# A change to a kernel

A Trainium2 kernel in Tile for eight cores. Each change is traced through the code before it is run; then its result is given, and at the end why.

## The inputs

From the reference program:

~~~python
D_MODEL = 1024
BATCH = 1
SEQ = 512
DEPTH = 2
N_MIXERS = 2
N_CONV = (DEPTH + 1) // 2
N_ATTN = DEPTH // 2
CONV_WIDTH = 31
N_HEADS = 16
HEAD_DIM = D_MODEL // N_HEADS
BLOCK_Q = 128
PEER_HEADS = 8
PEER_DQ = 256
PEER_DQH = PEER_DQ // 2
N_KEYS = 128
N_EXPERTS = N_KEYS * N_KEYS
PEER_TOPK = 16
PEER_CHUNK = 128
ADA_CHUNKS = 6
EPS = 1e-6
kernel_name = 'hybrid_conv_stickbreak_peer_adaln'
_drawn_inputs = setup_float32
def setup_float32(seed: int = 0) -> dict:
    key = jax.random.key(0)
    ks = jax.random.split(key, 24)
    D = D_MODEL
    n = jax.random.normal
    f = jnp.float32
    inv = D ** -0.5
    return {
        'x': n(ks[0], (BATCH, SEQ, D), f),
        'c': n(ks[1], (BATCH, D), f),
        'ada_w': n(ks[2], (DEPTH, D, ADA_CHUNKS * D), f) * (0.5 * inv),
        'ada_b': n(ks[3], (DEPTH, ADA_CHUNKS * D), f) * 0.01,
        'norm_mix_g': 1.0 + 0.02 * n(ks[4], (DEPTH, D), f),
        'norm_ffn_g': 1.0 + 0.02 * n(ks[5], (DEPTH, D), f),
        'cv_w_in': n(ks[6], (N_CONV, D, 2 * D), f) * inv,
        'cv_b_in': n(ks[7], (N_CONV, 2 * D), f) * 0.01,
        'cv_w_dw': n(ks[8], (N_CONV, CONV_WIDTH, D), f) * CONV_WIDTH ** -0.5,
        'cv_b_dw': n(ks[9], (N_CONV, D), f) * 0.01,
        'cv_ln_g': 1.0 + 0.02 * n(ks[10], (N_CONV, D), f),
        'cv_ln_b': n(ks[11], (N_CONV, D), f) * 0.01,
        'cv_w_out': n(ks[12], (N_CONV, D, D), f) * inv,
        'cv_b_out': n(ks[13], (N_CONV, D), f) * 0.01,
        'sb_w_qkv': n(ks[14], (N_ATTN, D, 3 * N_HEADS * HEAD_DIM), f) * inv,
        'sb_w_o': n(ks[15], (N_ATTN, N_HEADS * HEAD_DIM, D), f) * (N_HEADS * HEAD_DIM) ** -0.5,
        'pk_w_q': n(ks[16], (DEPTH, D, PEER_HEADS * PEER_DQ), f) * inv,
        'pk_keys': n(ks[17], (DEPTH, PEER_HEADS, 2, N_KEYS, PEER_DQH), f) * PEER_DQH ** -0.5,
        'pk_u': n(ks[18], (DEPTH, N_EXPERTS, D), f) * inv,
        'pk_v': n(ks[19], (DEPTH, N_EXPERTS, D), f),
        'final_g': 1.0 + 0.02 * n(ks[20], (D,), f),
    }
def setup_float32(seed=0):
    import zlib
    import numpy as np
    out = dict(_drawn_inputs(seed))
    spreads = {}
    factors = {'norm_mix_g': 2.736,
     'cv_b_in': 4.221,
     'cv_b_dw': 3.205,
     'cv_ln_g': 2.922,
     'cv_ln_b': 4.126,
     'cv_b_out': 3.014,
     'final_g': 2.939}
    for name, (base, spread) in spreads.items():
        noise = np.random.default_rng([zlib.crc32(name.encode()), seed]).standard_normal(out[name].shape)
        drawn = base * np.exp(spread * noise) if base else spread * noise
        out[name] = __import__('jax').numpy.asarray(drawn.astype(out[name].dtype))
    for name, factor in factors.items():
        out[name] = (out[name] * factor).astype(out[name].dtype)
    return out
def setup_inputs():
    return {k: jnp.asarray(v).astype(jnp.bfloat16) for k, v in setup_float32(0).items()}
~~~

## The kernel

This version passes the check below. Parts that the changes do not touch are left out, as marked.

~~~python
from concourse import mybir
import concourse.bass as bass
BF = mybir.dt.bfloat16
F16 = mybir.dt.float16
F32 = mybir.dt.float32
I32 = mybir.dt.int32
ALU = mybir.AluOpType
ACTF = mybir.ActivationFunctionType
AX = mybir.AxisListType
ET = mybir.EngineType
S8 = ("core_a", "core_b", "hbm")
GROUPS = [list(range(8))]
EPS = 1e-6
NEG = -3.0e38
SYNC = mybir.DependencyInfo(mybir.DependencyClass.Sync, mybir.DependencyReason.DATA)
def input_shard_spec():
    return {
        "c": (None, S8),
        "ada_w": (None, S8, None),
        "cv_w_dw": (None, None, S8),
        "cv_b_dw": (None, S8),
        "pk_w_q": (None, None, S8),
        "pk_keys": (None, S8, None, None, None),
# ... lines 24 to 26 left out
def kernel(tc, ins, outs):
    nc = tc.nc
    out = outs[0]
    V, A, P, T, SP = nc.vector, nc.scalar, nc.gpsimd, nc.tensor, nc.sync
    pid = SP.partition_id()
    with (
        tc.sbuf_pool(name="c", bufs=1) as cp,
        tc.sbuf_pool(name="big", bufs=1) as big,
        tc.psum_pool(name="psum", bufs=8) as pp,
    ):
        def psum(dt=F32, n=None):
            return pp.tile([128, n or (512 if dt == F32 else 1024)], dt, name="ps", tag="ps")
        def exchange(dst, src, **kw):
            with tc.collective(replica_groups=GROUPS, shared_outs=[dst], sems=1) as cc:
                inc = cc.remote_dma_broadcast_einops(dst, src, remote_sem=cc.sems[0], **kw)
                cc.wait_inc(cc.sems[0], inc, acquire=[dst], expected_ns=2500)
        def reduce_exchange(dst, src, pattern):
            with tc.collective(replica_groups=GROUPS, shared_ins=[src], shared_outs=[dst], sems=1) as cc:
                inc = cc.remote_dma_broadcast_einops(dst, src, remote_sem=cc.sems[0], reduce=pattern, op=ALU.add)
                cc.wait_inc(cc.sems[0], inc, acquire=[dst], acquire_for_writing=[src], expected_ns=2500)
        def bc(ap, shape, axis):
            return ap.unsqueeze(axis).to_broadcast(shape)
        flight = []
        def load(out_, in_, depth=2):
            i = SP.dma_start(out=out_, in_=in_)
            if len(flight) >= depth:
                tc.add_manual_dep(i.ins, flight[-depth].ins.name, SYNC, reason="bound the loads in flight")
            flight.append(i)
            return i
        vg = cp.tile([32, 128], BF, name="vg")
        vr = cp.tile([34, 128], BF, name="vr")
        vw = cp.tile([32, 128], BF, name="vw")
        cT = cp.tile([128, 1], BF, name="cT")
# ... lines 60 to 70 stand in the diff
            A.dma_start(out=vg[16:32, :], in_=ins["norm_ffn_g"].rearrange("l (r q) -> (l r) q", q=128))
        ada = [big.tile([128, 6144], BF, name=f"ada{l}", offset=81920 + 12288 * l) for l in range(2)]
        def load_ada(l, *parts):
            for i in parts:
                load(ada[l][:, 1024 * i:1024 * i + 1024], ins["ada_w"][l, :, 1024 * i:1024 * i + 1024], depth=3)
# ... lines 76 to 92 stand in the diff
        def load_wo(m, src):
            wo[m] = big.tile([128, 8, 1024], BF, name=f"wo{m}", offset=65536)
            for k in range(8):
                load(wo[m][:, k, :], src[128 * k:128 * k + 128, :], depth=2 if m else 3)
# ... lines 97 to 105 stand in the diff
                load(nat[l, a][:], ins["pk_u"][l, 128 * a:128 * a + 128, :], depth=2 if l else 3)
        def load_v(l):
            for a in range(16):
# ... lines 109 to 115 stand in the diff
        load_routing(0)
        load_u(0, *range(5, 16))
        load_ada(1, *range(6))
        onesf = cp.tile([128, 128], F32, name="onesf")
        P.memset(onesf[:], 1.0)
        id16 = cp.tile([128, 128], F16, name="id16")
        P.affine_select(out=id16[:], in_=onesf[:], pattern=[[-1, 128]], compare_op=ALU.is_equal, fill=0.0, base=0, channel_multiplier=1)
        idb = cp.tile([128, 128], BF, name="idb")
        V.tensor_copy(idb[:], id16[:])
        mean16 = cp.tile([128, 128], F16, name="mean16")
# ... lines 126 to 131 stand in the diff
        va = cp.tile([128, 128], F32, name="va")
        vc = cp.tile([128, 34], F32, name="vc")
        vwc = cp.tile([128, 32], F32, name="vwc")
        gmix = [va[:, 8 * l:8 * l + 8] for l in range(2)]
        gffn = [va[:, 16 + 8 * l:24 + 8 * l] for l in range(2)]
        lng, lnb, bout, fing = vc[:, 0:8], vc[:, 8:16], vc[:, 16:24], vc[:, 24:32]
        bin0, bin1, wdw, bdw = vc[:, 32:33], vc[:, 33:34], vwc[:, 0:31], vwc[:, 31:32]
        SH = [128, 8, 32]
        def flat(ap):
            return ap.rearrange("p a b -> p (a b)")
        def rsqrt(y, v, n):
            t = cp.tile([128, n], F32, name=f"nt{n}", tag=f"nt{n}", bufs=2)
            w = cp.tile([128, n], F32, name=f"nw{n}", tag=f"nw{n}", bufs=2)
            V.tensor_scalar(out=y.bitcast(I32), in0=v.bitcast(I32), scalar1=-0.5, scalar2=1597463007.0, op0=ALU.mult, op1=ALU.add)
            V.tensor_tensor(out=t[:], in0=y, in1=y, op=ALU.mult)
            V.tensor_scalar(out=y, in0=y, scalar1=0.37480021, scalar2=None, op0=ALU.mult)
            V.tensor_tensor(out=t[:], in0=t[:], in1=v, op=ALU.mult)
            V.scalar_tensor_tensor(out=w[:], in0=t[:], scalar=-3.337006270686025, in1=t[:], op0=ALU.add, op1=ALU.mult)
            V.scalar_tensor_tensor(out=y, in0=w[:], scalar=5.005098142192727, in1=y, op0=ALU.add, op1=ALU.mult)
        M = [None, None]
        msums = {}
        def mod_sums(l, j0, j1, i0=None, i1=None):
            i0, i1 = (j0, j1) if i0 is None else (i0, i1)
            pm = psum()
            if (l, j0) not in msums:
                msums[l, j0] = cp.tile([128, 8 * (j1 - j0)], F32, name=f"ms{l}{j0}")
            for b in range(8 * i0, 8 * i1):
                T.matmul(pm[:, b:b + 1], ada[l][:, 128 * b:128 * b + 128], ca[:], start=b == 8 * i0, stop=True, skip_group_check=True)
            (V.tensor_copy if j0 else A.copy)(msums[l, j0][:, 8 * (i0 - j0):8 * (i1 - j0)], pm[:, 8 * i0:8 * i1])
# ... lines 161 to 164 left out
        def mod_use(l, j0, j1):
            mg = msums[l, j0]
            if j0 == 0:
                M[l] = cp.tile([128, 6, 8], F32, name=f"m{l}")
            m = M[l][:, j0:j1, :]
            V.tensor_reduce(out=flat(m), in_=mg[:].rearrange("p r j -> p j r"), axis=AX.X, op=ALU.add)
            V.tensor_tensor(out=flat(m), in0=flat(m), in1=va[:, 32 + 48 * l + 8 * j0:32 + 48 * l + 8 * j1], op=ALU.add)
            for (j, g) in ((1, gmix[l]), (4, gffn[l])):
                if j0 <= j < j1:
                    V.scalar_tensor_tensor(out=M[l][:, j, :], in0=M[l][:, j, :], scalar=1.0, in1=g, op0=ALU.add, op1=ALU.mult)
        def mod(l, name):
            return M[l][:, ("b1", "a1", "g1", "b2", "a2", "g2").index(name), :]
        kT = {}
        def transpose_keys(l):
            kT[l] = cp.tile([128, 2, 128], BF, name="kT")
            ps = psum(BF)
            for c in range(2):
                T.transpose(ps[:, 128 * c:128 * c + 128], kn[l][:, c, :], idb[:])
            V.tensor_copy(flat(kT[l][:]), ps[:, 0:256])
        def transpose_u(l, *tiles):
            for a in tiles:
                UT[l, a] = big.tile([128, 1024], BF, name=f"UT{l}{a}", offset=(RB if l else RA) + 2048 * a)
                ps = psum(BF)
                for c in range(8):
# ... lines 189 to 202 stand in the diff
        xa = [cp.tile(SH, F32, name=f"xa{h}") for h in range(2)]
        hall = [None, None]
        def residual(h, pz, g, j0, j1, square=None):
            n = j1 - j0
            d = cp.tile([128, 8, 32], F32, name=f"dres{h}")
            V.tensor_tensor(out=d[:, j0:j1, :], in0=pz[:, 0:32 * n].rearrange("p (a b) -> p a b", b=32), in1=bc(g[:, j0:j1], [128, n, 32], 2), op=ALU.mult)
            V.tensor_tensor(out=xres[h][:, j0:j1, :], in0=xres[h][:, j0:j1, :], in1=d[:, j0:j1, :], op=ALU.add)
            if square is A:
                A.activation(flat(sqx[h][:, j0:j1, :]), flat(xres[h][:, j0:j1, :]), ACTF.Square)
            else:
                V.tensor_tensor(out=sqx[h][:, j0:j1, :], in0=xres[h][:, j0:j1, :], in1=xres[h][:, j0:j1, :], op=ALU.mult)
        def project_residual(h, src, w, g1, square=None):
            pj = psum()
            for j in range(8):
# ... lines 217 to 227 stand in the diff
            t = cp.tile([128, 8, 256], F16, name=f"hall{h}")
            exchange(t[:], flat(hm[:]), repeat="R p f -> S p R f")
            v = t[:].rearrange("p r (c t) -> p r c t", t=32)
# ... lines 231 to 281 stand in the diff
            if k0 == 0:
                dw[h] = psum()
            pc = dw[h]
            for k in range(k0, k1):
                T.matmul(pc[:, 0:256], diag[:, k, :], u[:, 256 * h + 2 + k:256 * h + 258 + k], start=k == 0, stop=k == 30)
            if k1 < 31:
                return
            cvs = cp.tile([128, 256], F16, name=f"cvs{h}")
            A.activation(cvs[:], pc[:, 0:256], ACTF.Identity, bias=bdw)
            cvr[h] = cp.tile(SH, F16, name=f"cvr{h}")
            exchange(cvr[h][:], cvs[:].rearrange("p (s t) -> p s t", t=32), rearrange="R p S f -> S p R f")
        xsT = {}
        def conv_residual_in(h):
            ps = psum(BF)
            xsT[h] = ps
            for k in range(8):
                T.transpose(ps[:, 32 * k:32 * k + 32], xs[h][:, 128 * k:128 * k + 128], idb[0:32, 0:32])
        def conv_residual_add(h):
            ps = xsT[h]
            V.tensor_tensor(out=xres[h][:], in0=ps[:, 0:256].rearrange("p (a b) -> p a b", b=32), in1=bc(gb[:], SH, 2), op=ALU.add)
        xc, yh = {}, {}
        def conv_ln_mean(h):
            pmu = psum()
            for k in range(8):
                T.matmul(pmu[:, 0:32], mean16[:], cvr[h][:, k, :], start=k == 0, stop=k == 7)
            xc[h] = xa[h]
            V.tensor_tensor(out=xc[h][:], in0=cvr[h][:], in1=bc(pmu[:, 0:32], SH, 1), op=ALU.subtract)
# ... lines 309 to 315 stand in the diff
            ysg = cp.tile(SH, F32, name=f"dres{h}")
            A.activation(flat(ysg[:]), flat(xc[h][:]), ACTF.Sigmoid)
            yh[h] = cp.tile(SH, F16, name=f"hm{h}")
            V.tensor_tensor(out=yh[h][:], in0=xc[h][:], in1=ysg[:], op=ALU.mult)
        iota7 = cp.tile([128, 128], I32, name="iota7")
        code = cp.tile([128, 2, 69], I32, name="code")
        iotan = cp.tile([128, 128, 16], F16, name="iotan")
        nones = cp.tile([128, 128], F16, name="nones")
        ntri = cp.tile([128, 128], F16, name="ntri")
        cmask = cp.tile([128, 128], F16, name="cmask")
        nmask = cp.tile([128, 128], F16, name="nmask")
        def late_constants():
            P.iota(iota7[:], pattern=[[1, 128]], base=0, channel_multiplier=0)
            P.iota(code[:, :, 0:32], pattern=[[0, 2], [16, 2], [1, 16]], base=0, channel_multiplier=0)
            P.iota(code[:, :, 32:47], pattern=[[0, 2], [16, 3], [1, 5]], base=32, channel_multiplier=0)
            P.iota(code[:, :, 47:69], pattern=[[0, 2], [16, 11], [1, 2]], base=80, channel_multiplier=0)
            for g in range(4):
                P.iota(iotan[:, 32 * g:32 * g + 32, :], pattern=[[1, 32], [0, 16]], base=32 * g, channel_multiplier=0, allow_small_or_imprecise_dtypes=True)
            P.memset(nones[:], -1.0)
            P.affine_select(out=ntri[:], in_=nones[:], pattern=[[-1, 128]], compare_op=ALU.is_ge, fill=0.0, base=0, channel_multiplier=1)
            P.affine_select(out=cmask[:], in_=onesf[:], pattern=[[1, 128]], compare_op=ALU.is_gt, fill=0.0, base=0, channel_multiplier=-1)
            P.tensor_scalar(out=nmask[:], in0=cmask[:], scalar1=1.0, scalar2=60000.0, op0=ALU.subtract, op1=ALU.mult)
        sk, tops, best, rt, RT, onehot, act, gr, yr = {}, {}, {}, {}, {}, {}, {}, {}, {}
        def scores(l, h, fill):
            pq = psum()
            for c in range(2):
                for k in range(8):
                    T.matmul(pq[:, 256 * c:256 * c + 256], wq[l][:, k, 128 * c:128 * c + 128], hall[h](k), start=k == 0, stop=k == 7)
            qT = cp.tile([128, 2, 256], F16, name=f"qT{h}")
            A.copy(flat(qT[:]), pq[:])
            fill()
            sk[h] = cp.tile([128, 4, 128], F32, name=f"sk{h}")
            pss = psum()
            for i in range(2):
                for c in range(2):
                    T.matmul(pss[:, 256 * i + 128 * c:256 * i + 128 * c + 128], qT[:, c, 128 * i:128 * i + 128], kT[l][:, c, :], start=True, stop=True)
# ... lines 352 to 354 left out
        def choose(l, h):
# ... lines 356 to 364 left out
            for (i0, ni, nj, s0) in ((0, 2, 16, 0), (2, 3, 5, 32), (5, 11, 2, 47)):
                shp = [128, 2, ni, nj]
                V.tensor_tensor(
                    out=cand[:, :, s0:s0 + ni * nj].rearrange("p h (i j) -> p h i j", j=nj),
                    in0=bc(tops[:, :, 0, i0:i0 + ni], shp, 3), in1=bc(tops[:, :, 1, 0:nj], shp, 2), op=ALU.add)
# ... lines 370 to 383 left out
            V.tensor_tensor(out=df[:], in0=best[:], in1=best[:, :, 0:1].to_broadcast([128, 2, 16]), op=ALU.subtract)
            ex = cp.tile([128, 2, 16], F32, name=f"ex{h}")
            A.activation(flat(ex[:]), flat(df[:]), ACTF.Exp)
            rk = cp.tile([128, 2, 32], I32, name=f"rk{h}")
            bi = flat(best[:]).bitcast(I32)
# ... lines 389 to 396 left out
            for c in range(2):
                V.tensor_tensor(out=ohr[c][:], in0=ohr[c][:], in1=bc(tif[:, :, c, :], shp, 3), op=ALU.mult)
            zs = cp.tile([128, 2], F32, name=f"zs{h}")
            V.tensor_reduce(out=zs[:], in_=ex[:], axis=AX.X, op=ALU.add)
            for c in range(2):
                with nc.allow_low_precision(reason="sum of one nonzero integer below 128"):
                    V.tensor_reduce(out=rt[h][:, 1 + c, :].rearrange("p (h k) -> p h k", k=16), in_=ohr[c][:].rearrange("p h r k -> p h k r"), axis=AX.X, op=ALU.add)
            rz = cp.tile([128, 2], F32, name=f"rz{h}")
            V.reciprocal(rz[:], zs[:])
            V.tensor_tensor(out=rt[h][:, 0, :].rearrange("p (a b) -> p a b", b=16), in0=ex[:], in1=bc(rz[:], [128, 2, 16], 2), op=ALU.mult)
        def send_choices(l, h):
            pr = psum(F16)
            for v in range(3):
                for i in range(2):
                    T.transpose(pr[0:16, 0:768].rearrange("p (s v t) -> p s v t", v=3, t=32)[:, 4 * i:4 * i + 4, v, :], rt[h][:, v, 16 * i:16 * i + 16], id16[:])
            rs16 = cp.tile([16, 8, 96], F16, name="rs16")
            V.tensor_copy(flat(rs16[:]), pr[0:16, 0:768])
            RT[h] = cp.tile([128, 96], F16, name=f"RT{h}")
            exchange(RT[h][:], rs16[:], rearrange="R k S f -> S (R k) f")
        def onehots(l, h):
            gate, i1v, i2v = RT[h][:, 0:32], RT[h][:, 32:64], RT[h][:, 64:96]
            i1i = cp.tile([128, 2, 32], I32, name="i1i")
            ob = [cp.tile([128, 128, 16], F16, name="ob", tag="ob", bufs=2) for _ in range(2)]
# ... lines 420 to 431 left out
            V.tensor_tensor(out=olo[:], in0=olo[:], in1=bc(gate, [128, 8, 32], 1), op=ALU.mult)
            for p in range(2):
                if p:
                    V.tensor_tensor(out=ob[p][:], in0=iotan[:], in1=bc(i2v[:, 16:32], shp, 1), op=ALU.is_equal)
                oa = cp.tile(shp, F16, name="oa", tag="oa", bufs=2)
# ... lines 437 to 441 left out
        def gates(l, h, p):
            ob, oa = onehot[h, p]
# ... lines 444 to 462 left out
        def weigh(l, h):
            for a in range(0, 16, 2):
                for b in range(2):
                    av = act[h][:, a + b, :].rearrange("p (s q t) -> p s q t", q=2, t=16)
                    V.tensor_tensor(out=av, in0=av, in1=gr[h][:, :, :, a + b, :].rearrange("p q s t -> p s q t"), op=ALU.mult)
        def expert_out(l, h, j, n, last):
            yp = yr[h, "out"] if (h, "out") in yr else None
            if yp is None:
                yp = cp.tile([128, 8, 4, 32], F16, name="yp", tag=f"yp{h}", bufs=1 + h)
                yr[h, "out"], yr[h, "j0"] = yp, j
            j0 = yr[h, "j0"]
            pv = psum()
            for b in range(n):
                for a in range(16):
                    T.matmul(pv[:, 256 * b:256 * b + 256], vt[l, a][:, 128 * (j + b):128 * (j + b) + 128], act[h][:, a, :], start=a == 0, stop=a == 15)
            eng = A.copy if j in ((0, 2, 6) if h == 0 else (2, 3, 6, 7)) else V.tensor_copy
            if l == 0:
                eng(yp[:, :, j - j0:j - j0 + n, :].rearrange("p s j t -> p j s t"), pv[:, 0:256 * n].rearrange("p (j s t) -> p j s t", s=8, t=32))
            else:
                for b in range(n):
                    dst = yp[:, :, j - j0 + b, :]
                    y = pv[:, 256 * b:256 * b + 256].rearrange("p (s t) -> p s t", t=32)
                    g2 = mod(1, "g2")[:, j + b:j + b + 1]
                    if eng == A.copy:
                        A.mul(dst, y, g2)
                    else:
                        V.tensor_scalar(out=dst, in0=y, scalar1=g2, scalar2=None, op0=ALU.mult)
            if last:
# ... lines 491 to 493 left out
                if summed:
                    t = cp.tile([128, 32 * m], F16, name=f"yq{h}", tag=f"yq{h}", bufs=2)
                    reduce_exchange(t[:], src, "R p S f -> S p f")
                else:
                    t = cp.tile([128, 8, 32 * m], F16, name=f"yr{h}", tag=f"yr{h}", bufs=2)
# ... lines 499 to 501 left out
        def reduce_out(l, h, j0):
            t, m, summed = yr[h, "in", j0]
            pz = t
            if not summed:
                pz = psum()
                for r in range(8):
                    T.matmul(pz[:, 0:32 * m], id16[:], t[:, r, :], start=r == 0, stop=r == 7)
            residual(h, pz, mod(l, "g2"), j0, j0 + m)
        qk, vv, zt, spt, et = {}, {}, {}, {}, {}
        wqkv = cp.tile([128, 8, 384], BF, name="wqkv")
        attn_off = [98304]
        def attn_tile(cols, name):
            t = big.tile([128, cols], F16, name=name, offset=attn_off[0])
            attn_off[0] += 2 * cols
            return t
        def attn_qkv(h):
            pq = psum()
            for s in range(2):
                for k in range(8):
                    T.matmul(pq[:, 256 * s:256 * s + 256], wqkv[:, k, 128 * s:128 * s + 128], hall[h](k), start=k == 0, stop=k == 7)
            qk[h] = attn_tile(512, f"qk{h}")
            A.mul(qk[h][:, 0:256], pq[:, 0:256], 0.125)
            V.tensor_copy(qk[h][:, 256:512], pq[:, 256:512])
            pv = psum()
            for k in range(8):
                T.matmul(pv[:, 0:256], wqkv[:, k, 256:384], hall[h](k), start=k == 0, stop=k == 7)
            vT = cp.tile([128, 256], F16, name="vT")
            A.copy(vT[:], pv[:, 0:256])
            pt = psum(F16)
            for i in range(2):
                T.transpose(pt[:, 128 * i:128 * i + 128], vT[:, 128 * i:128 * i + 128], id16[:])
# ... lines 533 to 537 left out
        def attn_scores(h, hd):
            lo = 64 * hd
            for b, bl in enumerate(blocks(h)):
                z = psum()
                zt[h, hd, b] = z
                w = bl[-1][1] + bl[-1][2]
                for (s, c0, n, t0) in bl:
                    T.matmul(z[:, c0:c0 + n], qk[s // 2][lo:lo + 64, 256 + 128 * (s % 2):384 + 128 * (s % 2)], qk[h][lo:lo + 64, t0:t0 + n], start=c0 == 0, stop=True, skip_group_check=True)
                sp = attn_tile(w, f"sp{h}{hd}{b}")
                spt[h, hd, b] = sp
                A.activation(sp[:], z[:, 0:w], ACTF.Softplus)
                if w == 384:
                    dg = sp[:].rearrange("p (a b) -> p a b", b=128)[:, 0:3:2, :]
                    V.tensor_tensor(out=dg, in0=dg, in1=bc(cmask[:], [128, 2, 128], 1), op=ALU.mult)
        def attn_sums(h, hd):
            flatb = [(b, x) for b, bl in enumerate(blocks(h)) for x in bl]
            for n1, (b, (s, c0, n, t0)) in enumerate(flatb):
                z = zt[h, hd, b]
                own = s >= 2 * h
                if own:
                    T.matmul(z[:, c0:c0 + 128], id16[:], nmask[:], start=False, stop=False, skip_group_check=True)
                for (b2, (s2, c2, n2, t2)) in flatb[n1:]:
                    T.matmul(z[:, c0 + t2 - t0:c0 + n], (ntri if s2 == s else nones)[:], spt[h, hd, b2][:, c2:c2 + n2], start=False, stop=s2 == 2 * h + 1, skip_group_check=True)
            for b, bl in enumerate(blocks(h)):
# ... lines 562 to 564 left out
                A.activation(e[:], zt[h, hd, b][:, 0:w], ACTF.Exp)
        orr = {}
        def attn_values(h):
            oT = cp.tile([128, 256], F16, name=f"cvs{h}")
            for hd in range(2):
                lo = 64 * hd
                po = psum()
                flatb = [(b, x) for b, bl in enumerate(blocks(h)) for x in bl]
                for n1, (b, (s, c0, n, t0)) in enumerate(flatb):
                    T.matmul(po[lo:lo + 64, t0:256], vv[s // 2][:, 128 * (s % 2) + lo:128 * (s % 2) + lo + 64], et[h, hd, b][:, c0:c0 + n], start=n1 == 0, stop=n1 == len(flatb) - 1, skip_group_check=True)
                V.tensor_copy(oT[lo:lo + 64, :], po[lo:lo + 64, 0:256])
            orr[h] = cp.tile(SH, F16, name=f"cvr{h}")
            exchange(orr[h][:], oT[:].rearrange("p (s t) -> p s t", t=32), rearrange="R p S f -> S p R f")
        pfin = {}
# ... lines 579 to 588 stand in the diff
            for j in range(4):
                SP.dma_start(out=fgt[32 * j:32 * j + 32, :, :], in_=ins["final_g"][:].rearrange("(q j p) -> j q p", j=4, p=128)[j].unsqueeze(0).to_broadcast([32, 2, 128]))
        def output_begin(h):
            for q in range(2):
                pfin[h, q] = psum()
                T.matmul(pfin[h, q][:, 0:128], flat(xres[h][:, 4 * q:4 * q + 4, :]), idf[:], start=True, stop=False, skip_group_check=True)
        def output_add(h, j0):
            t, m, summed = yr[h, "in", j0]
            q, lo = j0 // 4, 32 * (j0 % 4)
            dst = pfin[h, q][lo:lo + 32 * m, 0:128]
            for r in range(1 if summed else 8):
                T.matmul(dst, t[:] if summed else t[:, r, :], id16[:], start=False, stop=True, skip_group_check=True)
        fss = {}
        def output_squares(h, q):
            if q == 0:
                fss[h] = cp.tile([128, 2], F32, name=f"fss{h}")
            sq = cp.tile([128, 128], F32, name=f"fsq{h}", tag="junkf", bufs=1)
            A.activation(sq[:], pfin[h, q][:, 0:128], ACTF.Square, accum_out=fss[h][:, q:q + 1])
        def output(h):
            pm = psum()
            for q in range(2):
                T.matmul(pm[:, 0:1], flat(same[:]), fss[h][:, q:q + 1], start=q == 0, stop=q == 1)
            ve = cp.tile([128, 1], F32, name=f"fve{h}")
            V.tensor_scalar(out=ve[:], in0=pm[:, 0:1], scalar1=EPS, scalar2=None, op0=ALU.add)
            rs = cp.tile([128, 1], F32, name=f"frs{h}")
            P.tensor_tensor(out=rs[:], in0=ve[:], in1=epsc[:], op=ALU.pow)
            os_ = [cp.tile([128, 128], BF, name=f"os{h}{q}", tag=f"os{q}", bufs=1) for q in range(2)]
            oall = [big.tile([32, 8, 4, 128], BF, name=f"oall{h}{q}", offset=32768 + 16384 * h + 8192 * q) for q in range(2)]
            for q in range(2):
                V.scalar_tensor_tensor(out=os_[q][:], in0=pfin[h, q][:, 0:128], scalar=rs[:], in1=fgt[:, q, :], op0=ALU.mult, op1=ALU.mult)
            with tc.collective(replica_groups=GROUPS, shared_outs=[o[:] for o in oall], sems=2) as cc:
                inc = [cc.remote_dma_broadcast_einops(oall[q][:], os_[q][:], remote_sem=cc.sems[q], repeat="R (j t) f -> S t R j f", sizes={"t": 32}) for q in range(2)]
                for q in range(2):
                    cc.wait_inc(cc.sems[q], inc[q], acquire=[oall[q][:]], expected_ns=2500)
            for q in range(2):
                SP.dma_start(out=out[0, 256 * h:256 * h + 256, 512 * q:512 * q + 512].rearrange("(r t) d -> t r d", t=32), in_=oall[q][:].rearrange("t r j f -> t r (j f)"))
        def warm(n):
            ps = psum()
            for _ in range(n):
                T.matmul(ps[:, 0:128], mean16[:], mean16[:], start=True, stop=True)
        with tc.manual_schedule(engines={ET.PE}):
            with tc.manual_schedule(engines={ET.Activation, ET.DVE, ET.Pool}):
                V.tensor_tensor(out=ca[:], in0=csig[:], in1=cT[:], op=ALU.mult)
# ... lines 632 to 680 stand in the diff
            transpose_keys(0)
            def peer_start(l, hooks):
                scores(l, 0, lambda: expert_in(l, 0, 0))
                if 3 not in hooks or l:
                    choose(l, 0)
                for p in range(6):
                    if p:
                        expert_in(l, 0, p)
                    if p in hooks:
                        hooks[p]()
            def peer_front(l):
# ... lines 692 to 703 left out
                if l == 0:
                    mod_send(1, 0, 6)
                    mod_use(1, 0, 6)
# ... lines 707 to 729 left out
            def hook0():
                conv_ln_mean(1)
                transpose_u(0, 7)
            def hook1():
                conv_ln_norm(1)
                conv_ln_act(1)
                transpose_u(0, 8, 9)
            def hook2():
                transpose_u(0, 10, 11)
                project_residual(1, yh[1], wo[0], mod(0, "g1"))
            def hook3():
                normed_gather(1, mod(0, "a2"), mod(0, "b2"))
# ... lines 742 to 746 left out
            for k in range(3):
                load(wqkv[:, :, 128 * k:128 * k + 128], ins["sb_w_qkv"][0, :, bass.ds(pid * 128 + 1024 * k, 128)].rearrange("(k p) f -> p k f", p=128))
            load_wo(1, ins["sb_w_o"][0])
# ... lines 750 to 758 left out
            normed_gather(0, mod(1, "a1"), mod(1, "b1"))
# ... lines 760 to 774 left out
            normed_gather(1, mod(1, "a1"), mod(1, "b1"))
            transpose_u(1, 5)
            project_residual(0, orr[0], wo[1], mod(1, "g1"))
            transpose_u(1, 6, 7, 8)
            normed_gather(0, mod(1, "a2"), mod(1, "b2"))
# ... lines 780 to 785 left out
            def finish_attention():
                project_residual(1, orr[1], wo[1], mod(1, "g1"))
# ... lines 788 to 791 left out
            normed_gather(1, mod(1, "a2"), mod(1, "b2"))
# ... lines 793 to 815 left out
~~~

## The check

Each version is built for the chip and then run in the instruction-level simulator with its race detector on. The run must end, and the outputs must be finite and agree with the reference within bounds. A version can fail by a data race, a semaphore race, a deadlock, NaN or inf, wrong values, a read of memory that it has not written, or a refusal by the build. The simulator fills memory that was never written with NaN and refuses most reads of bytes that still belong to an earlier tile. Tile gives a tile its slot at its first write; tiles of one tag take their slots in the order in which the code first writes them, while other ready work may be reordered; a deadlock over slots is found when the kernel is built.

## Change 1, to the kernel above

~~~diff
--- before.py
+++ after.py
@@ -60,11 +60,11 @@
         def rows(ap):
             return ap.rearrange("(r q) -> r q", q=128)
         A.dma_start(out=cT[:], in_=ins["c"][0, :].rearrange("(p o) -> p o", o=1))
-        A.dma_start(out=vw[0:31, :], in_=ins["cv_w_dw"][0])
-        A.dma_start(out=vw[31:32, :], in_=ins["cv_b_dw"][0:1, :])
         csig = cp.tile([128, 1], F32, name="csig")
         adab = cp.tile([96, 128], BF, name="adab")
         with tc.manual_schedule(engines={ET.Activation}):
+            A.dma_start(out=vw[0:31, :], in_=ins["cv_w_dw"][0])
+            A.dma_start(out=vw[31:32, :], in_=ins["cv_b_dw"][0:1, :])
             A.activation(csig[:], cT[:], ACTF.Sigmoid)
             A.dma_start(out=adab[:], in_=ins["ada_b"].rearrange("l (r q) -> (l r) q", q=128))
             A.dma_start(out=vg[0:16, :], in_=ins["norm_mix_g"].rearrange("l (r q) -> (l r) q", q=128))
@@ -76,17 +76,19 @@
         xt = [cp.tile([128, 2, 1024], BF, name=f"xt{h}", tag="ob", bufs=2) for h in range(2)]
         win = big.tile([128, 8, 256], BF, name="win", offset=24576)
         xs = [big.tile([32, 1024], BF, name=f"xs{h}", offset=28672 + 2048 * h) for h in range(2)]
-        for h in range(2):
+        def load_x(h):
             for i in range(2):
                 load(xt[h][:, i, :], ins["x"][0, 256 * h + 128 * i:256 * h + 128 * i + 128, :], depth=3)
-            if h == 0:
-                load_ada(0, 0, 1)
+        load_ada(0, 0, 1)
+        load_x(0)
+        for g in (1, 0):
+            for k in (0, 4):
+                load(win[:, k:k + 4, 128 * g:128 * g + 128], ins["cv_w_in"][0, 128 * k:128 * k + 512, bass.ds(pid * 128 + 1024 * g, 128)].rearrange("(k p) f -> p k f", p=128), depth=3)
+            if g == 1:
                 SP.dma_start(out=vr[32:34, :], in_=ins["cv_b_in"][0].rearrange("(g q) -> g q", q=1024)[:, bass.ds(pid * 128, 128)])
-                for g in (1, 0):
-                    for k in (0, 4):
-                        load(win[:, k:k + 4, 128 * g:128 * g + 128], ins["cv_w_in"][0, 128 * k:128 * k + 512, bass.ds(pid * 128 + 1024 * g, 128)].rearrange("(k p) f -> p k f", p=128), depth=3)
                 for (r0, v) in ((0, ins["cv_ln_g"][0, :]), (8, ins["cv_ln_b"][0, :]), (16, ins["cv_b_out"][0, :]), (24, ins["final_g"][:])):
                     SP.dma_start(out=vr[r0:r0 + 8, :], in_=rows(v))
+        load_x(1)
         load_ada(0, 2, 3, 4, 5)
         wo, wq, kn, nat, vt, UT = {}, {}, {}, {}, {}, {}
         RA, RB = 0, 32768
@@ -97,9 +99,9 @@
         def load_routing(l):
             wq[l] = cp.tile([128, 8, 256], BF, name="wq")
             for k in (0, 4):
-                load(wq[l][:, k:k + 4, :], ins["pk_w_q"][l, 128 * k:128 * k + 512, :].rearrange("(k p) f -> p k f", p=128))
+                load(wq[l][:, k:k + 4, :], ins["pk_w_q"][l, 128 * k:128 * k + 512, :].rearrange("(k p) f -> p k f", p=128), depth=2 if l else 3)
             kn[l] = cp.tile([128, 2, 128], BF, name="kn")
-            load(kn[l][:], ins["pk_keys"][l, 0].rearrange("c n d -> n c d"))
+            SP.dma_start(out=kn[l][:], in_=ins["pk_keys"][l, 0].rearrange("c n d -> n c d"))
         def load_u(l, *tiles):
             for a in tiles:
                 nat[l, a] = big.tile([128, 1024], BF, name=f"nat{l}{a}", offset=(RA if l else RB) + 2048 * a)
@@ -109,7 +111,7 @@
                 vt[l, a] = big.tile([128, 1024], BF, name=f"vt{l}{a}", offset=(RA if l else RB) + 2048 * a)
                 load(vt[l, a][:], ins["pk_v"][l, 128 * a:128 * a + 128, :])
         for h in range(2):
-            load(xs[h][:], ins["x"][0, bass.ds(pid * 32 + 256 * h, 32), :], depth=3)
+            SP.dma_start(out=xs[h][:], in_=ins["x"][0, bass.ds(pid * 32 + 256 * h, 32), :])
         load_u(0, 0)
         load_wo(0, ins["cv_w_out"][0])
         load_u(0, 1, 2, 3, 4)
@@ -126,6 +128,8 @@
         V.memset(mean16[:], 1.0 / 1024.0)
         meanb = cp.tile([128, 128], BF, name="meanb")
         V.memset(meanb[:], 1.0 / 1024.0)
+        epsc = cp.tile([128, 1], F32, name="epsc")
+        P.memset(epsc[:], -0.5)
         u = cp.tile([128, 544], F16, name="u")
         V.memset(u[:, 0:32], 0.0)
         ca = cp.tile([128, 1], F16, name="ca")
@@ -189,14 +193,17 @@
                     T.transpose(ps[:, 128 * c:128 * c + 128], nat[l, a][:, 128 * c:128 * c + 128], idb[:])
                 eng = V.tensor_copy if a in ((0, 11, 13, 15) if l else (2, 4, 6, 8)) else A.copy
                 eng(UT[l, a][:], ps[:])
-        def rstd_of(h, sqb):
+        def rstd_of(h, sqb, eng=None):
             pv = psum()
             for k in range(8):
                 T.matmul(pv[:, 0:32], meanb[:], sqb[:, k, :], start=k == 0, stop=k == 7)
             ve = cp.tile([128, 32], F32, name=f"ve{h}")
             V.tensor_scalar(out=ve[:], in0=pv[:, 0:32], scalar1=EPS, scalar2=None, op0=ALU.add)
             rs = cp.tile([128, 32], F32, name=f"rs{h}")
-            rsqrt(rs[:], ve[:], 32)
+            if eng is P:
+                P.tensor_tensor(out=rs[:], in0=ve[:], in1=epsc[:].to_broadcast([128, 32]), op=ALU.pow)
+            else:
+                rsqrt(rs[:], ve[:], 32)
             return rs
         xres = [cp.tile(SH, F32, name=f"xres{h}") for h in range(2)]
         sqx = [cp.tile(SH, BF, name=f"sqx{h}") for h in range(2)]
@@ -217,11 +224,11 @@
                 for k in range(8):
                     T.matmul(pj[:, 32 * j:32 * j + 32], w[:, k, 128 * j:128 * j + 128], src[:, k, :], start=k == 0, stop=k == 7)
             residual(h, pj, g1, 0, 8, square)
-        def normed_gather(h, a, b, mid=None):
+        def normed_gather(h, a, b, mid=None, eng=None):
             V.tensor_tensor(out=xa[h][:], in0=xres[h][:], in1=bc(a, SH, 2), op=ALU.mult)
             if mid:
                 mid()
-            r = rstd_of(h, sqx[h])
+            r = rstd_of(h, sqx[h], eng)
             V.tensor_tensor(out=xa[h][:], in0=xa[h][:], in1=bc(r[:], SH, 1), op=ALU.mult)
             hm = cp.tile(SH, F16, name=f"hm{h}")
             V.tensor_tensor(out=hm[:], in0=xa[h][:], in1=bc(b, SH, 2), op=ALU.add)
@@ -231,51 +238,61 @@
             hall[h] = lambda c: v[:, :, c, :]
         ssq = cp.tile([128, 4], F32, name="ssq")
         rst = cp.tile([128, 4], F32, name="rst")
-        xn = [cp.tile([128, 2, 1024], F16, name=f"xn{h}", tag="oa", bufs=2) for h in range(2)]
-        xT = [big.tile([128, 8, 256], F16, name=f"xT{h}", offset=16384 + 4096 * h) for h in range(2)]
+        fr = [cp.tile([128, 7, 128], F32, name=f"fr{h}", tag="oa", bufs=2) for h in range(2)]
+        winm = big.tile([128, 8, 256], F16, name="winm", offset=61440)
+        bb = cp.tile([128, 2], F32, name="bb")
+        b1h = cp.tile([128, 8], F16, name="b1h")
+        xT = [big.tile([128, 8, 256], BF, name=f"xT{h}", offset=16384 + 4096 * h) for h in range(2)]
         diag = big.tile([128, 31, 128], BF, name="diag", offset=106496)
         gb = cp.tile([128, 8], F32, name="gb")
         def conv_norm(h):
             junk = [cp.tile([128, 1024], F16, name="junk", tag="gs", bufs=2) for _ in range(2)]
             s = ssq[:, 2 * h:2 * h + 2]
-            A.activation(junk[0][:], xt[h][:, 0, :], ACTF.Square, accum_out=s[:, 0:1])
-            V.tensor_tensor_reduce(out=junk[1][:], in0=xt[h][:, 1, :], in1=xt[h][:, 1, :], scale=1.0, scalar=0.0, op0=ALU.mult, op1=ALU.add, accum_out=s[:, 1:2])
+            A.activation(junk[0][:], xt[h][:, 0, :], ACTF.Square, scale=1.0 / 32.0, accum_out=s[:, 0:1])
+            V.tensor_tensor_reduce(out=junk[1][:], in0=xt[h][:, 1, :], in1=xt[h][:, 1, :], scale=1.0 / 1024.0, scalar=0.0, op0=ALU.mult, op1=ALU.add, accum_out=s[:, 1:2])
         def conv_rstd(h):
             s = ssq[:, 2 * h:2 * h + 2]
-            V.tensor_scalar(out=s, in0=s, scalar1=1.0 / 1024.0, scalar2=EPS, op0=ALU.mult, op1=ALU.add)
-            r = rst[:, 2 * h:2 * h + 2]
-            rsqrt(r, s, 2)
-        def conv_scale(h):
-            r = rst[:, 2 * h:2 * h + 2]
+            P.tensor_scalar(out=s, in0=s, scalar1=EPS, scalar2=None, op0=ALU.add)
+            P.tensor_tensor(out=rst[:, 2 * h:2 * h + 2], in0=s, in1=epsc[:].to_broadcast([128, 2]), op=ALU.pow)
+        def conv_rows(h):
+            ps = psum()
             for i in range(2):
-                V.tensor_scalar(out=xn[h][:, i, :], in0=xt[h][:, i, :], scalar1=r[:, i:i + 1], scalar2=None, op0=ALU.mult)
-        xp = {}
+                V.tensor_scalar(out=fr[h][:, i, :], in0=idb[:], scalar1=rst[:, 2 * h + i:2 * h + i + 1], scalar2=None, op0=ALU.mult)
+                T.matmul(ps[:, 128 * i:128 * i + 128], onesf[:], fr[h][:, i, :], start=True, stop=True)
+            A.copy(fr[h][:, 2:4, :], ps[:, 0:256].rearrange("p (a b) -> p a b", b=128))
         def conv_transpose(h):
-            for (c0, c1) in ((0, 4), (4, 7), (7, 8)):
-                ps = psum(F16)
-                xp[h, c0] = ps
-                for c in range(c0, c1):
-                    for i in range(2):
-                        T.transpose(ps[:, 256 * (c - c0) + 128 * i:256 * (c - c0) + 128 * i + 128], xn[h][:, i, 128 * c:128 * c + 128], id16[:])
-        def conv_modulate(h):
-            for (c0, c1) in ((4, 7), (0, 4), (7, 8)):
-                for c in range(c0, c1):
-                    a1, b1 = mod(0, "a1"), mod(0, "b1")
-                    pslice = xp[h, c0][:, 256 * (c - c0):256 * (c - c0) + 256]
-                    if c0 == 4:
-                        A.activation(xT[h][:, c, :], pslice, ACTF.Identity, bias=b1[:, c:c + 1], scale=a1[:, c:c + 1])
-                    else:
-                        V.tensor_scalar(out=xT[h][:, c, :], in0=pslice, scalar1=a1[:, c:c + 1], scalar2=b1[:, c:c + 1], op0=ALU.mult, op1=ALU.add)
-        def conv_in(h, mid=None):
-            pga = psum()
-            for g in (1, 0):
-                if g == 0 and mid:
-                    mid()
-                for n1, k in enumerate((0, 4, 1, 5, 2, 3, 6, 7)):
-                    T.matmul(pga[:, 256 * g:256 * g + 256], win[:, k, 128 * g:128 * g + 128], xT[h][:, k, :], start=n1 == 0, stop=n1 == 7)
-            sg = cp.tile([128, 256], F32, name=f"dres{h}")
-            A.activation(sg[:], pga[:, 256:512], ACTF.Sigmoid, bias=bin1)
-            V.scalar_tensor_tensor(out=u[:, 32 + 256 * h:288 + 256 * h], in0=pga[:, 0:256], scalar=bin0, in1=sg[:], op0=ALU.add, op1=ALU.mult)
+            for i, eng in ((0, A.copy), (1, V.tensor_copy)):
+                ps = psum(BF)
+                for c in range(8):
+                    T.transpose(ps[:, 128 * c:128 * c + 128], xt[h][:, i, 128 * c:128 * c + 128], idb[:])
+                eng(xT[h][:, :, 128 * i:128 * i + 128], ps[:].rearrange("p (c t) -> p c t", t=128))
+        def conv_weights(g):
+            for k in range(8):
+                s = slice(128 * g, 128 * g + 128)
+                if k % 4 == 3:
+                    A.mul(winm[:, k, s], win[:, k, s], mod(0, "a1")[:, k:k + 1])
+                else:
+                    V.tensor_scalar(out=winm[:, k, s], in0=win[:, k, s], scalar1=mod(0, "a1")[:, k:k + 1], scalar2=None, op0=ALU.mult)
+        def conv_bias():
+            V.tensor_copy(b1h[:], mod(0, "b1"))
+            ps = psum()
+            for g in range(2):
+                for k in range(8):
+                    T.matmul(ps[:, g:g + 1], win[:, k, 128 * g:128 * g + 128], b1h[:, k:k + 1], start=k == 0, stop=k == 7)
+            V.tensor_tensor(out=bb[:], in0=ps[:, 0:2], in1=vc[:, 32:34], op=ALU.add)
+        pg = {}
+        def conv_in(h, g):
+            pg[g] = psum()
+            for n1, k in enumerate((0, 1, 2, 4, 5, 3, 6, 7)):
+                T.matmul(pg[g][:, 0:256], winm[:, k, 128 * g:128 * g + 128], xT[h][:, k, :], start=n1 == 0, stop=n1 == 7)
+        def conv_scaled(h, g):
+            dst = flat(fr[h][:, 4:6, :]) if g else sg2[h]
+            V.tensor_tensor(out=dst, in0=pg[g][:, 0:256], in1=flat(fr[h][:, 2:4, :]), op=ALU.mult)
+            if g:
+                A.activation(dst, dst, ACTF.Sigmoid, bias=bb[:, 1:2])
+            else:
+                V.scalar_tensor_tensor(out=u[:, 32 + 256 * h:288 + 256 * h], in0=dst, scalar=bb[:, 0:1], in1=flat(fr[h][:, 4:6, :]), op0=ALU.add, op1=ALU.mult)
+        sg2 = [flat(fr[h][:, 0:2, :]) for h in range(2)]
         cvr = {}
         dw = {}
         def conv_dw(h, k0=0, k1=31):
@@ -309,7 +326,7 @@
             A.activation(flat(sqx[h][:]), flat(xc[h][:]), ACTF.Square)
             V.tensor_tensor(out=xc[h][:], in0=xc[h][:], in1=bc(lng, SH, 2), op=ALU.mult)
         def conv_ln_norm(h):
-            rs = rstd_of(h, sqx[h])
+            rs = rstd_of(h, sqx[h], None if h else P)
             V.tensor_tensor(out=xc[h][:], in0=xc[h][:], in1=bc(rs[:], SH, 1), op=ALU.mult)
         def conv_ln_act(h):
             V.tensor_tensor(out=xc[h][:], in0=xc[h][:], in1=bc(lnb, SH, 2), op=ALU.add)
@@ -579,10 +596,8 @@
         idf = big.tile([128, 128], F32, name="idf", offset=65536)
         same = big.tile([128, 4, 32], F32, name="same", offset=66048)
         fgt = big.tile([128, 2, 128], BF, name="fgt", offset=66560)
-        epsc = cp.tile([128, 1], F32, name="epsc")
         def output_constants():
             P.affine_select(out=idf[:], in_=onesf[:], pattern=[[-1, 128]], compare_op=ALU.is_equal, fill=0.0, base=0, channel_multiplier=1)
-            P.memset(epsc[:], -0.5)
             V.tensor_reduce(out=same[:, 0, :], in_=idf[:].rearrange("p (j t) -> p t j", t=32), axis=AX.X, op=ALU.add)
             V.tensor_scalar(out=same[:, 0, :], in0=same[:, 0, :], scalar1=1.0 / 1024.0, scalar2=None, op0=ALU.mult)
             V.tensor_copy(same[:, 1:4, :], bc(same[:, 0, :], [128, 3, 32], 1))
@@ -632,49 +647,60 @@
                 ps = psum(BF)
                 T.transpose(ps[:, 0:32], vw[:], idb[0:32, 0:32])
                 V.tensor_copy(vwc[:], ps[:, 0:32])
-                conv_norm(0)
                 mod_sums(0, 0, 2)
                 mod_send(0, 0, 2)
+                for k in range(8):
+                    V.tensor_scalar(out=diag[:, k, :], in0=idb[:], scalar1=wdw[:, k:k + 1], scalar2=None, op0=ALU.mult)
                 ps = psum(BF)
                 T.transpose(ps[:, 0:32], vg[:], idb[0:32, 0:32])
                 T.transpose(ps[:, 32:128], adab[:], idb[0:96, 0:96])
+                conv_norm(0)
                 A.copy(va[:], ps[:, 0:128])
-                warm(12)
+                conv_transpose(0)
                 conv_rstd(0)
-                conv_scale(0)
-                conv_transpose(0)
-                for k in range(15, 31, 4):
+                for k in range(19, 31, 4):
                     P.tensor_tensor(out=diag[:, k:k + 4, :], in0=bc(idb[:], [128, 4, 128], 1), in1=bc(wdw[:, k:k + 4], [128, 4, 128], 2), op=ALU.mult)
+                mod_use(0, 0, 2)
+                conv_weights(1)
+                conv_rows(0)
                 ps = psum(BF)
                 T.transpose(ps[:, 0:34], vr[:], idb[0:34, 0:34])
-                warm(8)
-                mod_use(0, 0, 2)
-                conv_modulate(0)
                 V.tensor_copy(vc[:], ps[:, 0:34])
-                for k in range(15):
+                conv_in(0, 1)
+                conv_weights(0)
+                conv_bias()
+                conv_scaled(0, 1)
+                conv_in(0, 0)
+                for k in range(15, 19):
+                    A.mul(diag[:, k, :], idb[:], wdw[:, k:k + 1])
+                conv_scaled(0, 0)
+                for k in range(8, 15):
                     V.tensor_scalar(out=diag[:, k, :], in0=idb[:], scalar1=wdw[:, k:k + 1], scalar2=None, op0=ALU.mult)
-                conv_in(0)
+                conv_transpose(1)
                 conv_norm(1)
                 conv_rstd(1)
-                conv_scale(1)
                 conv_dw(0)
+                conv_rows(1)
                 late_constants()
-                conv_transpose(1)
-                conv_modulate(1)
+                conv_in(1, 1)
+                conv_scaled(1, 1)
+                conv_in(1, 0)
+                conv_scaled(1, 0)
                 mod_sums(0, 2, 6)
+                conv_residual_in(0)
+                conv_dw(1, 0, 10)
+                conv_ln_mean(0)
                 mod_send(0, 2, 6)
-                conv_residual_in(0)
-                conv_ln_mean(0)
-                conv_in(1, lambda: conv_ln_norm(0))
+                conv_dw(1, 10, 14)
+                conv_ln_norm(0)
+                conv_dw(1, 14, 20)
+                conv_ln_act(0)
                 transpose_u(0, 0)
-                conv_ln_act(0)
-                conv_dw(1, 0, 10)
                 mod_use(0, 2, 6)
                 V.tensor_tensor(out=gb[:], in0=bout, in1=mod(0, "g1"), op=ALU.mult)
                 conv_residual_add(0)
                 project_residual(0, yh[0], wo[0], mod(0, "g1"), A)
-                normed_gather(0, mod(0, "a2"), mod(0, "b2"), lambda: conv_dw(1, 10, 21))
-                conv_dw(1, 21, 31)
+                normed_gather(0, mod(0, "a2"), mod(0, "b2"), lambda: conv_dw(1, 20, 31), P)
             conv_residual_in(1)
             conv_residual_add(1)
             transpose_u(0, 1, 2, 3, 4, 5, 6)
~~~

### Trace

1. Hunks in order.
- The `vw` loads move inside the Activation manual block.
- The `x`, `ada_w`, `cv_w_in`, `vr` loads are reordered by `load_x`. marker aside
- `epsc` ([128,1] F32) is made early.
- `rstd_of`, `normed_gather` and `conv_ln_norm` gain a Pool `pow` path.
- `xn` (tag `oa`) becomes `fr`. `winm` appears at offset 61440, `bb` and `b1h` are new, and `xT` becomes BF.
- `conv_norm` folds in 1/1024, and `conv_rstd` moves to Pool.
- `conv_rows`, `conv_weights`, `conv_bias`, `conv_in(h, g)` and `conv_scaled` replace scale, modulate and the old `conv_in`.
- The main sequence is reordered, and `diag` is split over V, A and P.

2. Algebra. The old path computes W^T(a1·r·x + b1) + bias. The new one forms `winm` = W·a1 and `pg` = winm^T x, multiplies by r per token in `conv_scaled`, and adds `bb` = W^T b1 + bin. r depends only on the token, so it commutes with the contraction. `bb[:, 0:1]` comes from `vc` column 32 and `bb[:, 1:2]` from column 33, as `bin0` and `bin1` did. The values agree.

3. The mean square. Square with `scale=1.0 / 32.0` sums x²/1024, and the V branch uses `scale=1.0 / 1024.0` on the product. `conv_rstd` then adds only EPS and raises to -0.5. The factor appears once in each branch.

4. Rows. For i=0, `fr[h][:, 0, :]` = idb·rst is a diagonal matrix. `onesf` as stationary sums over partitions, so every output partition holds rst of token n in column n. i=1 fills columns 128 to 255. `conv_transpose` writes `xT[h][:, :, 128 * i:128 * i + 128]`, the same token order. Both matmul operands are F32, and each output is one group of one matmul, the two together in 1 KiB of one bank. The second `start` clears bits only, as the Trainium skill's PSUM page says, so the first half's data stays.

5. `fr` planes. Planes 0:2 are the diagonal, 2:4 the copied rows, 4:6 the gate. `sg2[h]` is planes 0:2 again, written in `conv_scaled(h, 0)` after the row matmuls have read them; Tile tracks that WAR. Plane 6 is neither written nor read. Size is 7·128·4 = 3584 bytes against the 4096 of the old `xn`, so tag `oa` does not grow. Two tiles fill two slots, and the later `oa` tiles are first written after both are finished.

6. `conv_bias`. Columns 0 and 1 share a bank. For g=0 the eight matmuls finish before g=1's `start` clears bits. No matmul returns to column 0, so its sum stands. `b1h` is written by V after `mod_use(0, 0, 2)`, and `vc` is copied before `conv_bias` in the sequence. Mixed F16 and BF operands already occur with `ada` and `ca`.

7. `diag` coverage. V writes k 0..7, then 8..14; A writes 15..18; P writes `range(19, 31, 4)` = 19, 23, 27, each four planes, ending at 30. All 31 are present before `conv_dw(0)`. `wdw` is in `vwc`, copied before the first of them. `conv_dw(1)` runs 0-10, 10-14, 14-20, 20-31: no gap, `start` at 0, `stop` at 30, in its own bank.

8. Engine legality. Pool reads `s`, `epsc`, `ve` and writes `rst` and `rs`, all SBUF; the PSUM read of `pv` stays on V. `conv_scaled` has one PSUM input and one SBUF input on V. `A.mul` with a [128,1] scale also stands in `expert_out`. `psum(BF)` holds 1024 columns, exactly the eight 128-column transposes.

9. Does `epsc` exist before use? `P.memset(epsc[:], -0.5)` precedes every `pow`. The later memset is removed, and `output` reads the same tile, so no read lacks a writer.

10. Offsets. `xT` covers 16384 to 24576, `win` ends at 28672, `xs` ends at 32768. `winm` covers 61440 to 65536. `nat[0, a]` sits at 32768 + 2048a, so a=14 is 61440 and a=15 is 63488: `winm` lies exactly over these two. In code, `load_u(0, *range(5, 16))` comes before `conv_weights`. Question: does nat 14 take the bytes first? If so, `winm` would need `transpose_u(0, 14)`, which the manual order of PE puts much later, and the build would find a cycle.

11. A slot is taken at the first write, and these tiles bear different names, so only scheduled order decides. Each `load` waits for the one two or three back. Before nat 14 come ada 0,1 (0.5 MB), x0 0.5, win 0.5, x1 0.5, ada 2-5 1.0, u0 0.25, wo 2.0, u1-4 1.0, wq 0.5, u5-13 2.25: about 9 MB, at least 25 µs at the HBM rate of about 358 GB/s that the Trainium skill's DMA page gives. `winm` needs ada 0,1, `win`, the first modulation exchange (`expected_ns=2500`) and short V work, among others, likely within 15 µs. By timed scheduling `winm` is first. This margin is comfortable, though not a printed guarantee.

12. With `winm` first, nat 14 waits for `conv_in(1, 0)`. Does anything before that need a later load? Its inputs are `win`, `xt`, `ada` 0,1 and `vr`, all queued ahead of nat 14. `ada` 2-5 and `wo[0]` are also ahead. The first printed use after nat 14 in the chain is `mod_send(1, 0, 6)`, of the sums over `ada[1]`, in `peer_front`. No cycle arises on this side, and bytes of an earlier tile are never read.

13. PSUM slots. Long-lived tiles are `dw[1]` and `xsT[0]`; between them come single short banks from `mod_sums`, `pmu`, `pv`, `transpose_u`, `pj`. Eight slots suffice; while `conv_dw(1)` waits for its last part, `pv` of `rstd_of` needs one more bank only.

14. In-order engines. ACT runs the Square of `xt[0]` before `A.copy(va[:], ...)`, and PE's transposes into that bank need no ACT result beyond. V at `mod_use(0, 0, 2)` waits for the exchange, whose source copy is earlier on A. `gb` follows `mod_use(0, 2, 6)`, and `conv_residual_add(0)` follows `gb`. In `normed_gather(0)`, `mid` places the last `conv_dw(1)` and its exchange ahead of `pv`; its inputs are complete. Pool's `pow` for half 0 in `conv_ln_norm(0)` and `normed_gather(0)` sits after `late_constants`, which needs only constants.

15. Load tracks. `xt` tiles are first written 0 then 1 in tag `ob`, as `load_x(0)` and `load_x(1)` are ordered. `xs` and `kn` outside `flight` remain tracked by Tile. All `vr` rows 0..33 are still loaded.

16. Forecast: the algebra, coverage and operands hold. The riskiest access is `winm` over nat 14 and 15, closed by the bounded chain in `load`, which puts nat 14 some 9 MB behind. A build deadlock over that overlap is the remaining possibility; a pass is likelier.

Verdict before the run: it passes the check (chance of passing: 76 in 100).

### Result

The version deadlocked.

~~~text
concourse.bass_interp.DeadlockException: Deadlock detected!
Tile kn_1755 (needed by I-1756, InstDMACopy from kernel.py::104) is waiting for a slot of tag 'kn' (without tag= or offset=, a tile's tag is its name) of pool 'c' (bufs=1); all of that tag's slots are held by kn_171.
Tile winm_229 (needed by I-328, InstActivation from kernel.py::273) is waiting for a slot of tag 'offset=61440 bytes=4096 bufs=1 align_bytes=32' of pool 'big' (bufs=1); live tiles on the bytes of that tag's free slots: nat014_191, nat015_193.
Tile vt00_1259 (needed by I-1260, InstDMACopy from kernel.py::51) is waiting for a slot of tag 'offset=32768 bytes=2048 bufs=1 align_bytes=32' of pool 'big' (bufs=1); all of that tag's slots are held by nat00_149.
Tile vt01_1261 (needed by I-1262, InstDMACopy from kernel.py::51) is waiting for a slot of tag 'offset=34816 bytes=2048 bufs=1 align_bytes=32' of pool 'big' (bufs=1); all of that tag's slots are held by nat01_160.
If the tiles on a line above must be live at the same time, raise bufs= for their tag or give some of them another tag.
If tiles on the same bytes must be live at the same time, give one of them other bytes, for example with offset= or a larger ring window.
Core 0, ins I-326, InstTensorScalarPtr from kernel.py::275 deadlocked waiting for instruction I-325, InstTensorScalarPtr from kernel.py::275 to start in instruction I-326
Core 0, ins I-327, InstTensorScalarPtr from kernel.py::275 deadlocked waiting for instruction I-326, InstTensorScalarPtr from kernel.py::275 to start in instruction I-327
Core 0, ins I-332, InstActivation from kernel.py::273 deadlocked waiting for instruction I-328, InstActivation from kernel.py::273 to start in instruction I-332
Core 0, ins I-334, InstTensorScalarPtr from kernel.py::260 deadlocked waiting for instruction I-331, InstTensorScalarPtr from kernel.py::275 to start in instruction I-334
[cut]
~~~

## Trying a fix

The message says `winm_229` (I-328) waits for bytes 61440 to 65536, live under `nat014_191` and `nat015_193`. `load_u(0, *range(5, 16))` stands before `conv_weights(1)`. Tile keeps the first writes of overlapping offset tiles in program order, so the loads own the bytes, whatever the timing argued in step 11. Nat 14 and 15 are freed only by their transposes, likely in left-out lines, and the manual PE order puts `conv_in(0, 1)`, which needs `winm`, ahead of them. The `kn_1755`, `vt00_1259` and `vt01_1261` waits fit as consequences; the message is cut. The added `winm` line sets it off. A repair by other bytes needs 4096 bytes whose earlier tiles are finished and whose later tiles come after `conv_in(1, 0)`. Offset 12288 lies under UT 6 and 7, just below `xT`; moving the loads would reorder far more.

~~~diff
--- before.py
+++ after.py
@@ -240,5 +240,5 @@
         rst = cp.tile([128, 4], F32, name="rst")
         fr = [cp.tile([128, 7, 128], F32, name=f"fr{h}", tag="oa", bufs=2) for h in range(2)]
-        winm = big.tile([128, 8, 256], F16, name="winm", offset=61440)
+        winm = big.tile([128, 8, 256], F16, name="winm", offset=12288)
         bb = cp.tile([128, 2], F32, name="bb")
         b1h = cp.tile([128, 8], F16, name="b1h")
~~~

`winm` now covers 12288 to 16384, below `xT` at 16384, and no printed tile is written there earlier. UT 6 and 7 of layer 0 are first written after `conv_in(1, 0)`, the last reader, so their wait closes no cycle. The space total does not grow. The remaining risks are a left-out early tile on these bytes, or a PSUM wait or numerical fault that the deadlock hid; both look smaller than the cured fault. Chance of passing: 84 in 100.

The patched version passed the check.

The pass confirms that `winm` at 12288 removes the cycle; the patched version was not run on a chip. It does not show where nat 14 and 15 are transposed; those lines are left out, but no printed line up to `conv_in(0, 1)` transposes them. The `kn`, `vt00` and `vt01` waits follow from printed lines: `transpose_keys(0)`, `transpose_u(0, 0)` and `transpose_u(0, 1, 2, 3, 4, 5, 6)`, the reads that release their holders, stand behind `conv_in(0, 1)` in the order of PE. The patch cures the fault and gives up nothing: PE order already puts `conv_in(1, 0)` before the transposes into UT 6 and 7.

## Why change 1 failed

The rule that decides is that, of overlapping tiles placed by offset, Tile keeps the first writes in program order, and each waits for the last use of the tiles written earlier on its bytes. How soon a load would finish does not enter. Before the change no printed tile shared the bytes of nat 14 and 15 this early: the convolution read `win` directly and put its modulated input in `xT`, from 16384 on.

On a chip. The build stops while the instructions are being ordered, so no program exists and nothing reaches a chip.

The trace in hindsight. Step 11 went wrong. It took the overlap that step 10 had found and closed it with "By timed scheduling `winm` is first", converting megabytes into microseconds. `load` adds a dependency only between loads two or three apart; no line orders nat 14 after `winm`. Step 10 had already asked the right question and stated the cycle, and the program order that it noted, `load_u(0, *range(5, 16))` before `conv_weights`, was the answer.

The 9 MB does recount: with 2 KiB rows over 128 partitions, each piece of 1024 columns is 0.25 MiB, so `load_ada(0, 2, 3, 4, 5)` is 1 MiB and the items listed sum to 9.0 MiB, `load_ada(0, 0, 1)` included. The count was right; using it to order slots was the error.

Step 12 tested only the favourable order, and step 16 called the load chain a closing line although step 11 admitted it was no guarantee.

To carry over. When a new fixed-offset tile shares bytes with prefetched tiles, compare the first writes in program order; an estimate of load time does not order slots. If the prefetch comes first and its release lies behind the new tile's consumers in the manual order of an engine, a cycle follows. Then reverse the program order of the two first writes, provided that no wait of the one now first, nor of any later use of its tile, leads back to the other, or give the new tile bytes where neither its wait for the earlier tiles nor the later tiles' wait for it closes a cycle.
